# Rotary embedding kernel: data movement regrouped onto one five-slot SBUF buffer, with multi-batch DMAs and float32 staging views inside it

A Trainium2 kernel in Tile, reviewed for correctness before it was run.

## The reference

~~~python
import numpy as np
def setup_inputs():
    batch, seq_len, num_heads, head_dim = (8, 2048, 16, 64)
    return {'x': np.random.randn(batch, seq_len, num_heads, head_dim).astype(np.float32), 'cos': np.random.randn(seq_len, head_dim // 2).astype(np.float32), 'sin': np.random.randn(seq_len, head_dim // 2).astype(np.float32)}
def reference(x: np.ndarray, cos: np.ndarray, sin: np.ndarray) -> np.ndarray:
    head_dim = x.shape[-1]
    x1 = x[..., :head_dim // 2].copy()
    x2 = x[..., head_dim // 2:].copy()
    cos = cos[None, :, None, :].copy()
    sin = sin[None, :, None, :].copy()
    out1 = x1 * cos - x2 * sin
    out2 = x1 * sin + x2 * cos
    return np.concatenate([out1, out2], axis=-1).astype(np.float32)
import numpy as _np_drawn
_drawn = setup_inputs
def setup_inputs():
    _np_drawn.random.seed(165775339)
    return _drawn()
~~~

## The kernel before

This version passed the check below.

~~~python
from contextlib import ExitStack
import concourse.bass as bass
import concourse.tile as tile
from concourse import bass_utils, mybir
from concourse._compat import with_exitstack
@with_exitstack
def kernel_body(
    ctx: ExitStack,
    tc: tile.TileContext,
    x: bass.AP,
    cos: bass.AP,
    sin: bass.AP,
    out: bass.AP,
):
    nc = tc.nc
    f16 = mybir.dt.float16
    f32 = mybir.dt.float32
    B, S, H, D = x.shape
    Dh = D // 2
    P = nc.NUM_PARTITIONS
    J = S // P
    NBUF = 5
    const_pool = ctx.enter_context(tc.tile_pool(name="rope_const", bufs=1))
    io_pool = ctx.enter_context(tc.tile_pool(name="rope_io", bufs=NBUF))
    tmp_pool = ctx.enter_context(tc.tile_pool(name="rope_tmp", bufs=1))
    JA = 4
    JE = 2
    JF = 1
    head = io_pool.tile([P, JA, H, D], f32, tag="xt")
    x0 = x[0].rearrange("(p j) h d -> p j (h d)", j=J)
    sin_f = const_pool.tile([P, J, Dh], f32)
    cos_f = const_pool.tile([P, J, Dh], f32)
    cos_h = const_pool.tile([P, J, Dh], f16)
    sin_h = const_pool.tile([P, J, D], f16)
    nc.sync.dma_start(out=sin_f, in_=sin.rearrange("(p j) d -> p j d", j=J))
    nc.sync.dma_start(
        out=head.rearrange("p j h d -> p (j h d)"),
        in_=x0[:, 0:JA, :].rearrange("p j f -> p (j f)"),
    )
    nc.sync.dma_start(out=cos_f, in_=cos.rearrange("(p j) d -> p j d", j=J))
    loads = []
    def load(b):
        xt = io_pool.tile([P, J, H, D], f16, tag="xt")
        j0 = JA if b == 0 else 0
        dma = nc.gpsimd.dma_start(
            out=xt[:, j0:J, :, :].rearrange("p j h d -> p (j h d)"),
            in_=x[b].rearrange("(p j) h d -> p j (h d)", j=J)[:, j0:J, :].rearrange("p j f -> p (j f)"),
        )
        loads.append(dma)
        return xt
    def store(b, xt, j0=0):
        return nc.gpsimd.dma_start(
            out=out[b].rearrange("(p j) h d -> p j (h d)", j=J)[:, j0:J, :].rearrange("p j f -> p (j f)"),
            in_=xt[:, j0:J, :, :].rearrange("p j h d -> p (j h d)"),
        )
    def rotate(xt, j0, j1):
        v = tmp_pool.tile([P, J, H, D], f16)
        n = j1 - j0
        js = slice(j0, j1)
        shape = [P, n, H, 2, Dh]
        sin_b = sin_h[:, js, :].rearrange("p j (e d) -> p j e d", e=2).unsqueeze(2).to_broadcast(shape)
        cos_b = cos_h[:, js, :].unsqueeze(2).to_broadcast([P, n, 2 * H, Dh])
        xe = xt[:, js, :, :].rearrange("p j h (e d) -> p j h e d", e=2)
        nc.vector.tensor_mul(
            out=v[:, js, :, :].rearrange("p j h (e d) -> p j h e d", e=2),
            in0=xe[:, :, :, ::-1, :],
            in1=sin_b,
        )
        xw = xt[:, js, :, :].rearrange("p j h (e d) -> p j (h e) d", d=Dh)
        nc.vector.tensor_mul(out=xw, in0=xw, in1=cos_b)
        xa = xt[:, js, :, :].rearrange("p j h d -> p (j h d)")
        nc.vector.tensor_add(out=xa, in0=xa, in1=v[:, js, :, :].rearrange("p j h d -> p (j h d)"))
    tiles = [load(0)]
    tiles.append(load(1))
    def narrow_head(j0, j1):
        nc.scalar.copy(
            out=tiles[0][:, j0:j1, :, :].rearrange("p j h d -> p (j h d)"),
            in_=head[:, j0:j1, :, :].rearrange("p j h d -> p (j h d)"),
        )
    nc.scalar.copy(out=sin_h[:, :, Dh:D], in_=sin_f)
    nc.scalar.mul(out=sin_h[:, :, 0:Dh], in_=sin_f, mul=-1.0)
    narrow_head(0, JF)
    nc.scalar.copy(out=cos_h, in_=cos_f)
    narrow_head(JF, JA)
    rotate(tiles[0], 0, JF)
    def part(b, j0, j1):
        return (
            out[b].rearrange("(p j) h d -> p j (h d)", j=J)[:, j0:j1, :].rearrange("p j f -> p (j f)"),
            tiles[b][:, j0:j1, :, :].rearrange("p j h d -> p (j h d)"),
        )
    def store_rows(b, j0, j1):
        dst, src = part(b, j0, j1)
        return nc.gpsimd.dma_start(out=dst, in_=src)
    first = store_rows(0, 0, JF)
    ring = [loads[0], loads[1], first]
    for b in range(2, NBUF):
        tiles.append(load(b))
        ring.append(loads[b])
    for a, b in zip(ring[1:], ring[:-1]):
        tc.add_manual_dep(
            a.ins,
            b.ins.name,
            mybir.DependencyInfo(mybir.DependencyClass.NoSync, mybir.DependencyReason.DATA),
            reason="order of the ring",
        )
    for b in range(B):
        rotate(tiles[b], JF if b == 0 else 0, J)
        if b < B - 1:
            st = store(b, tiles[b], JF if b == 0 else 0)
            if b == 0:
                tc.add_manual_dep(
                    st.ins,
                    first.ins.name,
                    mybir.DependencyInfo(mybir.DependencyClass.NoSync, mybir.DependencyReason.DATA),
                    reason="order of the ring",
                )
        if b + NBUF < B:
            tiles.append(load(b + NBUF))
    dst, src = part(B - 1, 0, 9)
    gate = nc.gpsimd.dma_start(out=dst, in_=src)
    dst, src = part(B - 1, 9, J - JE)
    rest = nc.gpsimd.dma_start(out=dst, in_=src)
    tc.add_manual_dep(
        rest.ins,
        gate.ins.name,
        mybir.DependencyInfo(mybir.DependencyClass.NoSync, mybir.DependencyReason.DATA),
        reason="order of the ring",
    )
    dst, src = part(B - 1, J - JE, J)
    tail = io_pool.tile([P, JE, H, D], f32, tag="xt")
    nc.scalar.copy(out=tail.rearrange("p j h d -> p (j h d)"), in_=src)
    end = nc.sync.dma_start(out=dst, in_=tail.rearrange("p j h d -> p (j h d)"))
    tc.add_manual_dep(
        end.ins,
        gate.ins.name,
        mybir.DependencyInfo(mybir.DependencyClass.Sync, mybir.DependencyReason.DATA),
        reason="the last rows go out behind this part",
    )
_INS = ['x', 'cos', 'sin']
_OUTS = [((8, 2048, 16, 64), 'float32')]
def kernel(**inputs):
    import numpy as _np
    import concourse.bacc as _bacc
    import concourse.tile as _tile
    from concourse import mybir as _mybir
    from concourse.bass_utils import run_bass_kernel_spmd as _run
    nc = _bacc.Bacc("TRN2", target_bir_lowering=False, num_devices=1)
    arrays, args = {}, []
    for name in _INS:
        a = _np.ascontiguousarray(inputs[name])
        if a.dtype.kind in "iu":
            a = a.astype(_np.int64)
        arrays[f"in_{name}_dram"] = a
        args.append(nc.dram_tensor(f"in_{name}_dram", a.shape, _mybir.dt.from_np(a.dtype), kind="ExternalInput").ap())
    for i, (shape, dtype) in enumerate(_OUTS):
        dt = _mybir.dt.from_np(_np.dtype(dtype))
        args.append(nc.dram_tensor(f"out_{i}_dram", shape, dt, kind="ExternalOutput").ap())
    with _tile.TileContext(nc) as tc:
        kernel_body(tc, *args)
    r = _run(nc, [arrays], core_ids=[0])
    got = tuple(r.results[0][f"out_{i}_dram"] for i in range(len(_OUTS)))
    return got[0]
~~~

## The change

The rewrite replaces the rotating tile pool with one explicit float16 buffer of five batch slots, so that a single SWDGE DMA can move two or three batches at once. The float32 staging areas for the first four rows and the last two rows become bitcast views of slots that are idle at that moment. All Pool-queue DMAs pass through one `queue` helper that pins their order. The arithmetic on VectorE stays the same, and the early one-row rotate and store of batch 0 is dropped.

~~~diff
--- before.py
+++ after.py
@@ -18,119 +18,93 @@
     B, S, H, D = x.shape
     Dh = D // 2
     P = nc.NUM_PARTITIONS
     J = S // P
-    NBUF = 5
-    const_pool = ctx.enter_context(tc.tile_pool(name="rope_const", bufs=1))
-    io_pool = ctx.enter_context(tc.tile_pool(name="rope_io", bufs=NBUF))
-    tmp_pool = ctx.enter_context(tc.tile_pool(name="rope_tmp", bufs=1))
+    SLOTS = 5
     JA = 4
     JE = 2
-    JF = 1
-    head = io_pool.tile([P, JA, H, D], f32, tag="xt")
-    x0 = x[0].rearrange("(p j) h d -> p j (h d)", j=J)
-    sin_f = const_pool.tile([P, J, Dh], f32)
-    cos_f = const_pool.tile([P, J, Dh], f32)
-    cos_h = const_pool.tile([P, J, Dh], f16)
-    sin_h = const_pool.tile([P, J, D], f16)
+    pool = ctx.enter_context(tc.tile_pool(name="rope", bufs=1))
+    buf = pool.tile([P, SLOTS, J, H, D], f16)
+    v = pool.tile([P, J, H, D], f16)
+    sin_f = pool.tile([P, J, Dh], f32)
+    cos_f = pool.tile([P, J, Dh], f32)
+    cos_h = pool.tile([P, J, Dh], f16)
+    sin_h = pool.tile([P, J, D], f16)
+    def words(slot, rows):
+        flat = buf[:, slot, 0 : 2 * rows].rearrange("p j h d -> p (j h d)")
+        return flat.bitcast(f32)
+    head = words(SLOTS - 1, JA)
+    tail = words(SLOTS - 2, JE)
+    rows_in = x.rearrange("b (p j) h d -> p b (j h d)", j=J)
+    rows_out = out.rearrange("b (p j) h d -> p b (j h d)", j=J)
+    W = H * D
     nc.sync.dma_start(out=sin_f, in_=sin.rearrange("(p j) d -> p j d", j=J))
-    nc.sync.dma_start(
-        out=head.rearrange("p j h d -> p (j h d)"),
-        in_=x0[:, 0:JA, :].rearrange("p j f -> p (j f)"),
-    )
+    nc.sync.dma_start(out=head, in_=rows_in[:, 0, 0 : JA * W])
     nc.sync.dma_start(out=cos_f, in_=cos.rearrange("(p j) d -> p j d", j=J))
-    loads = []
-    def load(b):
-        xt = io_pool.tile([P, J, H, D], f16, tag="xt")
-        j0 = JA if b == 0 else 0
-        dma = nc.gpsimd.dma_start(
-            out=xt[:, j0:J, :, :].rearrange("p j h d -> p (j h d)"),
-            in_=x[b].rearrange("(p j) h d -> p j (h d)", j=J)[:, j0:J, :].rearrange("p j f -> p (j f)"),
-        )
-        loads.append(dma)
-        return xt
-    def store(b, xt, j0=0):
-        return nc.gpsimd.dma_start(
-            out=out[b].rearrange("(p j) h d -> p j (h d)", j=J)[:, j0:J, :].rearrange("p j f -> p (j f)"),
-            in_=xt[:, j0:J, :, :].rearrange("p j h d -> p (j h d)"),
-        )
-    def rotate(xt, j0, j1):
-        v = tmp_pool.tile([P, J, H, D], f16)
+    ring = []
+    def queue(dst, src):
+        dma = nc.gpsimd.dma_start(out=dst, in_=src)
+        if ring:
+            tc.add_manual_dep(
+                dma.ins,
+                ring[-1].ins.name,
+                mybir.DependencyInfo(mybir.DependencyClass.NoSync, mybir.DependencyReason.DATA),
+                reason="order of the ring",
+            )
+        ring.append(dma)
+        return dma
+    def part(b, n, j0, j1):
+        s = b % SLOTS
+        return buf[:, s : s + n, j0:j1].rearrange("p n j h d -> p n (j h d)")
+    def load(b, n=1, j0=0):
+        return queue(part(b, n, j0, J), rows_in[:, b : b + n, j0 * W : J * W])
+    def store(b, n=1, j0=0, j1=J):
+        return queue(rows_out[:, b : b + n, j0 * W : j1 * W], part(b, n, j0, j1))
+    def rotate(b, j0=0, j1=J):
         n = j1 - j0
         js = slice(j0, j1)
+        xt = buf[:, b % SLOTS, js]
+        vt = v[:, js]
         shape = [P, n, H, 2, Dh]
         sin_b = sin_h[:, js, :].rearrange("p j (e d) -> p j e d", e=2).unsqueeze(2).to_broadcast(shape)
         cos_b = cos_h[:, js, :].unsqueeze(2).to_broadcast([P, n, 2 * H, Dh])
-        xe = xt[:, js, :, :].rearrange("p j h (e d) -> p j h e d", e=2)
+        xe = xt.rearrange("p j h (e d) -> p j h e d", e=2)
         nc.vector.tensor_mul(
-            out=v[:, js, :, :].rearrange("p j h (e d) -> p j h e d", e=2),
-            in0=xe[:, :, :, ::-1, :],
-            in1=sin_b,
+            out=vt.rearrange("p j h (e d) -> p j h e d", e=2), in0=xe[:, :, :, ::-1, :], in1=sin_b
         )
-        xw = xt[:, js, :, :].rearrange("p j h (e d) -> p j (h e) d", d=Dh)
+        xw = xt.rearrange("p j h (e d) -> p j (h e) d", d=Dh)
         nc.vector.tensor_mul(out=xw, in0=xw, in1=cos_b)
-        xa = xt[:, js, :, :].rearrange("p j h d -> p (j h d)")
-        nc.vector.tensor_add(out=xa, in0=xa, in1=v[:, js, :, :].rearrange("p j h d -> p (j h d)"))
-    tiles = [load(0)]
-    tiles.append(load(1))
+        xa = xt.rearrange("p j h d -> p (j h d)")
+        nc.vector.tensor_add(out=xa, in0=xa, in1=vt.rearrange("p j h d -> p (j h d)"))
     def narrow_head(j0, j1):
         nc.scalar.copy(
-            out=tiles[0][:, j0:j1, :, :].rearrange("p j h d -> p (j h d)"),
-            in_=head[:, j0:j1, :, :].rearrange("p j h d -> p (j h d)"),
+            out=buf[:, 0, j0:j1].rearrange("p j h d -> p (j h d)"), in_=head[:, j0 * W : j1 * W]
         )
+    load(0, j0=JA)
+    load(1)
     nc.scalar.copy(out=sin_h[:, :, Dh:D], in_=sin_f)
     nc.scalar.mul(out=sin_h[:, :, 0:Dh], in_=sin_f, mul=-1.0)
-    narrow_head(0, JF)
     nc.scalar.copy(out=cos_h, in_=cos_f)
-    narrow_head(JF, JA)
-    rotate(tiles[0], 0, JF)
-    def part(b, j0, j1):
-        return (
-            out[b].rearrange("(p j) h d -> p j (h d)", j=J)[:, j0:j1, :].rearrange("p j f -> p (j f)"),
-            tiles[b][:, j0:j1, :, :].rearrange("p j h d -> p (j h d)"),
-        )
-    def store_rows(b, j0, j1):
-        dst, src = part(b, j0, j1)
-        return nc.gpsimd.dma_start(out=dst, in_=src)
-    first = store_rows(0, 0, JF)
-    ring = [loads[0], loads[1], first]
-    for b in range(2, NBUF):
-        tiles.append(load(b))
-        ring.append(loads[b])
-    for a, b in zip(ring[1:], ring[:-1]):
-        tc.add_manual_dep(
-            a.ins,
-            b.ins.name,
-            mybir.DependencyInfo(mybir.DependencyClass.NoSync, mybir.DependencyReason.DATA),
-            reason="order of the ring",
-        )
-    for b in range(B):
-        rotate(tiles[b], JF if b == 0 else 0, J)
-        if b < B - 1:
-            st = store(b, tiles[b], JF if b == 0 else 0)
-            if b == 0:
-                tc.add_manual_dep(
-                    st.ins,
-                    first.ins.name,
-                    mybir.DependencyInfo(mybir.DependencyClass.NoSync, mybir.DependencyReason.DATA),
-                    reason="order of the ring",
-                )
-        if b + NBUF < B:
-            tiles.append(load(b + NBUF))
-    dst, src = part(B - 1, 0, 9)
-    gate = nc.gpsimd.dma_start(out=dst, in_=src)
-    dst, src = part(B - 1, 9, J - JE)
-    rest = nc.gpsimd.dma_start(out=dst, in_=src)
-    tc.add_manual_dep(
-        rest.ins,
-        gate.ins.name,
-        mybir.DependencyInfo(mybir.DependencyClass.NoSync, mybir.DependencyReason.DATA),
-        reason="order of the ring",
-    )
-    dst, src = part(B - 1, J - JE, J)
-    tail = io_pool.tile([P, JE, H, D], f32, tag="xt")
-    nc.scalar.copy(out=tail.rearrange("p j h d -> p (j h d)"), in_=src)
-    end = nc.sync.dma_start(out=dst, in_=tail.rearrange("p j h d -> p (j h d)"))
+    narrow_head(0, JA)
+    load(2, 3)
+    rotate(0)
+    rotate(1)
+    store(0, 2)
+    rotate(2)
+    store(2)
+    load(5, 2)
+    load(7)
+    rotate(3)
+    rotate(4)
+    store(3, 2)
+    rotate(5)
+    rotate(6)
+    store(5, 2)
+    rotate(7)
+    gate = store(7, j1=9)
+    store(7, j0=9, j1=J - JE)
+    nc.scalar.copy(out=tail, in_=buf[:, (B - 1) % SLOTS, J - JE : J].rearrange("p j h d -> p (j h d)"))
+    end = nc.sync.dma_start(out=rows_out[:, B - 1, (J - JE) * W : J * W], in_=tail)
     tc.add_manual_dep(
         end.ins,
         gate.ins.name,
         mybir.DependencyInfo(mybir.DependencyClass.Sync, mybir.DependencyReason.DATA),
~~~

## The check

The check is the build for the chip, then a run in the instruction-level simulator with its race detector on. The run must end, and the outputs must be finite and agree with the reference within bounds. The ways it can end:

A. it passes
B. a data race: two accesses to the same memory (SBUF, PSUM or DRAM) that nothing orders, a PSUM bank conflict among them
C. a semaphore race: a wait that different increments can meet, or an increment or clear that is not ordered with a wait and can change what the wait sees
D. deadlock or hang: instructions wait on each other for ever, whether the build finds the cycle, the simulator stops, or the run times out
E. NaN or inf turns up in an output or on the way
F. wrong values: finite, but they differ from the reference by more than the check allows
G. a read of memory that was never written or still holds another tile's data, or an access out of bounds
H. the build refuses the kernel: no space, an operand or instruction that the hardware rules do not allow, or a check of the builder such as low-precision accumulation
I. the chip stops the program with an error

## The review, before the run

**Space.** `buf` takes 5·16·1024·2 bytes = 160 KiB per partition and `v` takes 32 KiB. `sin_f` and `cos_f` take 2 KiB each, `cos_h` 1 KiB and `sin_h` 2 KiB. The total is 199 KiB, the same as before. The Trainium skill's SBUF page gives about 208 KiB usable, so it fits. The six tiles have six tags, so no slot is shared and no slot wait can arise.

**Float32 views.** `words(4, 4)` covers 8 f16 rows of slot 4, 16 KiB, which is 4096 f32. That matches `rows_in[:, 0, 0 : JA * W]`. `words(3, 2)` covers 4 rows of slot 3, 2048 f32, which matches the last store. Every offset and the partition step are even in f16 elements, so the bitcast is exact and 4-byte aligned.

**Head, slot 4.** The sync DMA writes it, `narrow_head(0, JA)` reads it on ScalarE, and `load(2, 3)` then overwrites slots 2 to 4. The load is traced after the copy on the same tile, so Tile gives it a WAR wait.

**Tail, slot 3.** Its previous contents are batch 3, written by `load(2, 3)`, rotated, and read by `store(3, 2)`. The ScalarE copy into `tail` is traced after that store and must wait for its completion. This ordering depends on the tracker comparing an f32 view with f16 accesses by bytes. If it compared raw element indices, offset 24576 would look like slot 1 row 8 and the wait on `store(3, 2)` could be missed. The source rows 14–15 lie in slot 2 (7 % 5), disjoint from slot 3, and follow `rotate(7)`.

**Slot reuse.** `load(5, 2)` writes slots 0 and 1 after `store(0, 2)`. `load(7)` writes slot 2 after `store(2)`. No multi-batch group wraps the ring: starts 2, 0, 3 and 0 with counts 3, 2, 2 and 2 end at slots 4, 1, 4 and 1. All uses of `s : s + n` are in range.

**Pool queue order.** The order is load 0, load 1, load 2–4, store 0–1, store 2, load 5–6, load 7, store 3–4, store 5–6, then two parts of 7. Each entry waits only on earlier queue entries, or on compute fed by them and by the sync loads. `load(2, 3)` needs only the head copy. `store(0, 2)` needs rotates 0 and 1, whose loads are already issued. The manual edges all run forward in program order, as does `end` after `gate`, so no cycle exists.

**Coverage.** Slot 0 rows 0–3 come from the head copy and rows 4–15 from `load(0, j0=JA)`, so `rotate(0)` reads only written bytes. Batches 0 to 6 are stored whole. Batch 7 goes out as rows 0–9, 9–14 and 14–16. Nothing is missed or written twice.

**DMA shapes.** `rows_in` has steps 16384 (p), 2048·1024 (b) and 1, with `(j h d)` contiguous. Both sides are `[128, n, rows*1024]`. Dim 0 alone carries the partition. The casts stay on GpSimd, and the sync DMAs are f32 to f32. `load(2, 3)` triples the number of runs per partition, which is still 384 long runs in all.

**Engine operands.** `xt = buf[:, b % SLOTS, js]` has the same free steps as the old tile (1024, 64, ±32, 1). Only the implied partition step grows, to 81920 elements. The broadcasts are unchanged.

**`v`.** It is now one tile written eight times. Each rotate's first multiply has a WAR on the previous add, on the same engine and tracked by Tile.

**Numerics.** The f16 path and formulas are identical to the version that passed. Rows 14–15 of batch 7 are widened from f16 as before.

**Least trusted place.** It is `flat.bitcast(f32)`, a size-changing view of a tile that has no address yet. Both the builder's acceptance and the byte-exact tracking of `tail` against `store(3, 2)` rest on it. Nothing in the code contradicts either.

Chances: A 81%, B 6%, C 1%, D 2%, E 1%, F 2%, G 2%, H 5%, I 0%.

Forecast: A.

## The result

The version passed the check. It also gave the right result on a Trainium2 chip.

## Why

The change trades separate pool tiles for regions of one tile, so safety no longer comes from slot allocation. It comes from Tile's overlap tracking inside `buf`, and from the code order in which accesses are traced. Four places carry the risk.

**Head in slot 4.** The sync DMA writes `head`, `narrow_head(0, JA)` reads it, and `load(2, 3)` then overwrites slots 2 to 4. The load stands after the copy in the code, so it must wait for that read. The two loads queued earlier touch only slots 0 and 1: `load(0, j0=JA)` and `load(1)`. Had `head` been placed in slot 1, or had `load(2, 3)` stood above `narrow_head(0, JA)`, the tracked order would have put the batch data first. The copy would then have read f16 pairs as float32 and given wrong values (not run).

**Tail in slot 3.** `words(SLOTS - 2, JE)` covers rows 0 to 3 of slot 3, where batch 3 lived. The last reader of those bytes is `store(3, 2)`, traced well before `nc.scalar.copy(out=tail, ...)`. The copy's other dependency, `rotate(7)`, does not cover this. It leads back through `load(7)`, which is queued before `store(3, 2)`. The direct overlap of `tail` with that store is therefore what should order the two.

The view starts at byte 98304, which is f32 index 24576. Read as an f16 index, that would be slot 1 row 8, and the wait would attach to `store(5, 2)` instead. The same misreading of `head` gives slot 2, which `load(2, 3)` covers anyway, so only `tail` would lose its direct wait. The race detector raised nothing and the output was right. That fits byte-exact tracking, though the tracker's code is not printed.

**Slots refilled by grouped loads.** `load(5, 2)` needs slots 0 and 1, which `store(0, 2)` reads; `load(7)` needs slot 2, which `store(2)` reads. Both stores stand earlier in the code and earlier in the ring. Raising either load above its store would have overwritten rotated rows before they left (not run). Every group ends at or below slot 4, so `buf[:, s : s + n, j0:j1]` never wraps. A `load(4, 2)` would ask for slots 4 and 5, past the end.

**The ring edges.** `queue` adds an edge from each Pool DMA to `ring[-1]`, always forward in code order. The data dependencies also run forward, and `end` follows `gate`. No cycle can form. Pinning `load(5, 2)` ahead of `store(0, 2)` while the data order stayed reversed would have made one (not run).

**Numbers.** `rotate` issues the same three VectorE operations, with the same free-dimension steps and full-size shapes as in the earlier version that passed. Rows 0 to 3 of batch 0 come through the ScalarE copy, the rest through casting loads, so every row is written before it is rotated. Batch 7 leaves as rows 0–8, 9–13 and 14–15 without gap or overlap.

The build also settles two doubts: the footprint of 199 KiB per partition fits, and `flat.bitcast(f32)` on a slice of a tile is accepted. The evidence does not show which waits Tile emitted, nor how much slack each one had.

## On a chip

The Trainium skill's DMA page says that sharing a queue does not make one DMA's writes land before a later DMA reads them, and that the ordering a kernel author has is the completion semaphore. The one chip result reported was right, which agrees with those waits being present but does not measure their margin.

## The review in hindsight

The forecast was right. The step that decided it was walking each reused slot in code order: `load(2, 3)` after the head copy, `load(5, 2)` after `store(0, 2)`, `load(7)` after `store(2)`, and `tail` after `store(3, 2)`. Checking that no group wraps the ring closed the bounds question with numbers.

The review named the bitcast view as the least trusted place and worked out the misreading at index 24576. It closed that doubt only with "Nothing in the code contradicts either", and the run settled the builder's acceptance; on the tracking it raised no race, which agrees with byte-exact comparison but does not prove it.

It could have narrowed the doubt further. The same misreading of `head` lands in slot 2, inside `load(2, 3)`, so only `tail` would have lost its direct wait. It also did not say whether any indirect chain would order `tail` behind `store(3, 2)`. Following `rotate(7)` back to `load(7)` shows that chain misses the store.

## What to carry to other kernels

When several pool tiles are merged into one hand-managed buffer, list for each region its last reader and its next writer, and check that the reader stands first in the code, because overlap tracking follows that order. For a dtype-changing view, compute its byte range and find the last access to those bytes under another dtype. For grouped transfers over a ring, check that start slot plus count never passes the end. Queue position is no substitute for a tracked dependency: the Trainium skill's DMA page names the completion semaphore as the ordering a kernel author has between DMAs.
